# A change to a kernel

A Trainium2 kernel in Tile. Each change is traced through the code before it is run; then its result is given, and at the end why.

## The inputs

From the reference program:

~~~python
D_MODEL = 1024
BATCH = 1
SEQ = 1024
DEPTH = 1
A_GROUPS = 4
A_GROUP_DIM = 128
A_WIDTH = A_GROUPS * A_GROUP_DIM
A_CHUNK = 128
DN_HEADS = 4
DN_HEAD_DIM = 128
DN_WIDTH = DN_HEADS * DN_HEAD_DIM
DN_CONV = 5
DN_CHUNK = 64
MLA_HEADS = 4
MLA_Q_RANK = 384
MLA_KV_RANK = 256
MLA_NOPE = 128
MLA_ROPE = 64
MLA_V = 128
MLA_WIDTH = MLA_HEADS * MLA_V
ROPE_THETA = 10000.0
Q_BLOCK = 128
MAX_POS_OFFSET = 4096
N_BRANCH = 3
BRANCH_WIDTH = 512
D_FF = 2816
FFN_CONV = 3
RMS_EPS = 1e-6
LN_EPS = 1e-5
IN_SIZES = (2 * A_WIDTH, 3 * DN_WIDTH, DN_WIDTH, 2 * DN_HEADS, 2 * DN_HEADS,
            MLA_Q_RANK, MLA_KV_RANK, MLA_ROPE, N_BRANCH * D_MODEL)
N_IN = 2 * A_WIDTH + 3 * DN_WIDTH + DN_WIDTH + 4 * DN_HEADS + MLA_Q_RANK + MLA_KV_RANK + MLA_ROPE + N_BRANCH * D_MODEL
kernel_name = "hybrid_gmlp_deltanet_mla_encoder"
_first_inputs = setup_inputs
_narrow_inputs = setup_inputs
~~~

The reference program's inputs, by name, type and shape:

~~~text
x: float32 [1, 1024, 1024]
c: float32 [1, 1024]
positions: int32 [1, 1024]
w_ada: float32 [1, 1024, 6144]
b_ada: float32 [1, 6144]
norm_w: float32 [1, 4, 1024]
w_in: float32 [1, 1024, 6864]
b_gate: float32 [1, 3, 1024]
a_ln_w: float32 [1, 512]
a_ln_b: float32 [1, 512]
a_w_sp: float32 [1, 4, 128, 128]
a_b_sp: float32 [1, 4, 128]
dn_conv_w: float32 [1, 5, 1536]
dn_a_log: float32 [1, 2, 4]
dn_dt_bias: float32 [1, 2, 4]
dn_o_norm_w: float32 [1, 128]
mla_q_norm_w: float32 [1, 384]
mla_kv_norm_w: float32 [1, 256]
mla_w_uq: float32 [1, 384, 768]
mla_w_ukv: float32 [1, 256, 1024]
w_branch: float32 [1, 3, 512, 1024]
w_o: float32 [1, 1024, 1024]
ffn_w_up: float32 [1, 1024, 5632]
ffn_conv_w: float32 [1, 3, 5632]
ffn_conv_b: float32 [1, 5632]
ffn_w_down: float32 [1, 2816, 1024]
~~~

## The kernel

This version passes the check below. Parts that the changes do not touch are left out, as marked.

~~~python
import math
from contextlib import ExitStack
from itertools import chain
import numpy as np
import concourse.bass as bass
import concourse.tile as tile
from concourse import mybir
from concourse.masks import make_identity
F32 = mybir.dt.float32
F32R = mybir.dt.float32r
F16 = mybir.dt.float16
I32 = mybir.dt.int32
# ... lines 13 to 15 left out
PSUM = bass.MemoryType.PSUM
DRAM = bass.MemoryType.DRAM
P = 128
D = 1024
S = 1024
KT = D // P
NH = 4
DFF = 2816
# ... lines 24 to 26 left out
def prep(inp):
# ... lines 28 to 44 left out
    cols = [g * P for g in range(4)]
# ... lines 46 to 85 left out
class InOrder:
    def __init__(self, tc, eng):
        self.tc, self.eng, self.last = tc, eng, None
    def __getattr__(self, name):
        def call(*args, **kw):
            ins = getattr(self.eng, name)(*args, **kw)
            if self.last is not None:
                info = mybir.DependencyInfo(mybir.DependencyClass.NoSync, mybir.DependencyReason.DATA)
                self.tc.add_manual_dep(ins.ins, self.last, info, reason="order")
# ... lines 95 to 97 left out
class Tensor:
    def __init__(self, nc, tc):
        self.nc, self.tc, self.kept, self.last, self.t = nc, tc, False, None, 0.0
    def queue(self, ins, moving, passes):
        if self.kept and self.last is not None:
            info = mybir.DependencyInfo(mybir.DependencyClass.NoSync, mybir.DependencyReason.DATA)
            self.tc.add_manual_dep(ins.ins, self.last, info, reason="order")
# ... lines 105 to 107 left out
    def matmul(self, out, w, x, **kw):
        self.queue(self.nc.tensor.matmul(out, w, x, **kw), x, 4 if x.dtype == F32 else 1)
    def transpose(self, out, x, ident):
        self.queue(self.nc.tensor.transpose(out, x, ident), ident, 2)
def build(nc, tc, I, out, dbg=None, stop=None):
    V, A, G, SY = nc.vector, nc.scalar, nc.gpsimd, nc.sync
    T = Tensor(nc, tc)
    main = ExitStack()
    def pool(es, name, bufs=1, side="left", space=None):
        kw = dict(name=name, bufs=bufs)
        if space is not None:
            kw["space"] = space
        else:
            kw["side"] = side
        if space != DRAM:
            kw["reuse_waits"] = "tile"
        return es.enter_context(tc.tile_pool(**kw))
# ... lines 125 to 128 left out
    dram = pool(main, "dram", space=DRAM)
    def ctile(name, shape, dt=F32, src=None):
# ... lines 131 to 134 left out
    def r32(t):
        return t.bitcast(F32)
    def split(hi, lo, src, eng=None, keep=False):
        ins = A.copy(hi, src)
        if keep:
            tc.keep_in_program_order(ins)
        (eng or V).tensor_tensor(lo, src, r32(hi), op=ALU.subtract)
    def mm3(ps, wh, wl, xh, xl, start, stop):
        T.matmul(ps, wh, xh, start=start, stop=False)
        T.matmul(ps, wh, xl, start=False, stop=False)
        T.matmul(ps, wl, xh, start=False, stop=stop)
    ident = ctile("ident", [P, P])
# ... lines 147 to 162 left out
    psE = ExitStack()
    ps_mm = pool(psE, "ps_mm0", 8, space=PSUM)
# ... lines 165 to 173 left out
    def w_split(pl, src, shape, tag, bufs=2, rawbufs=2, parts=1, keep=False, raw=None):
        if raw is None:
            raw = pl.tile(shape, F32, tag=tag + "r", name=tag + "r", bufs=rawbufs)
# ... lines 177 to 185 left out
    with ExitStack() as es:
        xp = pool(es, "sx", side="right")
        tp = pool(es, "s0", side="right")
# ... lines 189 to 191 left out
        T.kept = True
# ... lines 193 to 195 left out
        junk = tp.tile([P, D], F32, tag="hf", name="junk", bufs=2)
        xs = []
        for t in range(KT):
            xs.append(xp.tile([P, D], F32, tag="x", name="x", bufs=6))
# ... lines 200 to 212 left out
            pt = ps_mm.tile([P, 512], F32, tag="mm", name="cb")
# ... lines 214 to 229 left out
            pts = [ps_mm.tile([P, 512], F32, tag="mm", name="xT") for _ in range(2)]
# ... lines 231 to 239 left out
        def nl_mm(t, k, ps, w, n):
            tk = slice(t * P, (t + 1) * P)
            wh, wl = [m[:, min(k, m.shape[1] - 1), :] for m in w]
# ... lines 243 to 249 left out
        def nl_tile():
            return ps_mm.tile([P, 512], F32, tag="mm", name="nl")
        nls = [nl_tile() for _ in range(KT)]
        mods = tp.tile([P, 2 * KT], F32, tag="mods", name="mods")
        raws, wn0 = [], []
        def wn_hi(k):
            raws.append(tp.tile([P, 480], F32, tag="wnr", name="wnr", bufs=2))
            SY.dma_start(raws[k], I["w_nl"][k])
            wn0.append([tp.tile([P, 1, 480], F32R, tag=f"wn{m}", name=f"wn{m}", bufs=3) for m in "hl"])
# ... lines 259 to 274 left out
            f = tp.tile([P, S], F32, tag="hf", name="hf", bufs=2)
# ... lines 276 to 285 left out
        T.kept = False
    def proj_t(f, evac):
        for _ in proj_steps(load_t(f), evac):
# ... lines 289 to 291 left out
    def proj_steps(w, evac):
        wh, wl = w
        for hf in range(2):
            ps = ps_mm.tile([P, 512], F32, tag="mm", name="pj")
# ... lines 296 to 313 left out
    def stile(name, shape, src=None):
# ... lines 315 to 323 left out
    lnb, gg = stile("lnb", [P, 8, 8]), stile("gg", [P, 8, 8])
# ... lines 325 to 328 left out
    A.activation(az, az, AF.Exp, scale=-1.0)
    tc.keep_in_program_order(A.activation(al_b, al_b, AF.Exp))
    A.activation(az, az, AF.Ln, bias=one1)
    V.scalar_tensor_tensor(az, zz, 0.0, az, op0=ALU.max, op1=ALU.add)
# ... lines 333 to 335 left out
    pt = ps_mm.tile([P, 512], F32, tag="mm", name="gps")
# ... lines 337 to 341 left out
    V.tensor_tensor(GLb, Gc, lnb, op=ALU.add)
# ... lines 343 to 348 left out
    psE = ExitStack()
    ps_mm = pool(psE, "ps_mm", 2, space=PSUM)
# ... lines 351 to 354 left out
    def ctile2(name, shape, dt=F32, src=None):
# ... lines 356 to 369 left out
    def dtile(tag, shape, dt=F32, bufs=1):
        return dp.tile(shape, dt, tag=tag, name=tag, bufs=bufs)
# ... lines 372 to 374 left out
    def conv_silu(h, which):
        w = dn_conv[:, h, which, :]
        raw = []
# ... lines 378 to 454 left out
            at = dtile("at", [P, 4, P], bufs=4)
# ... lines 456 to 573 left out
        V.tensor_scalar(ssq, ssq, RMS_EPS, None, op0=ALU.add)
# ... lines 575 to 585 left out
        V.tensor_tensor(o2, oss, oss, op=ALU.mult)
        V.tensor_tensor(so, so, o2, op=ALU.mult)
        V.tensor_scalar(so, so, 1.0 / (P * P), RMS_EPS, op0=ALU.mult, op1=ALU.add)
        G.tensor_tensor(so, so, mhalf[:, 0:8], op=ALU.pow)
        V.tensor_tensor(so, so, oss, op=ALU.mult)
        V.tensor_scalar(so, so, float(P) ** -0.5, None, op0=ALU.mult)
        for eng, n in ((V, 0), (G, 4)):
# ... lines 593 to 596 left out
        for hf in range(2):
# ... lines 598 to 610 left out
        def squares(src, n, keep=None):
# ... lines 612 to 631 left out
        for nm in ("Gp", "nGp", "rowL", "negr", "kds"):
# ... lines 633 to 652 left out
        for hf in range(2):
# ... lines 654 to 664 left out
        for hf in range(2):
# ... lines 666 to 678 left out
        for hf in range(2):
# ... lines 680 to 691 left out
    T.kept = True
# ... lines 693 to 699 left out
    for _ in fill:
        pass
    T.kept = False
# ... lines 703 to 713 left out
    gt2w = late.tile([P, D], F32, tag="gt2w", name="gt2w")
# ... lines 715 to 727 left out
    ADAB = 4
# ... lines 729 to 768 left out
    with ExitStack() as es:
        tp = pool(es, "sa", side="right")
# ... lines 771 to 782 left out
        for c in range(2):
            raw = vN[:, :, c * 256 : c * 256 + 256]
# ... lines 785 to 789 left out
        for c in range(2):
            for t in range(KT):
                ps = ps_mm.tile([P, 512], F32, tag="mm", name="av")
                tk = slice(t * P, (t + 1) * P)
                for k in range(KT):
                    wh, wl = wv[2 * c + k // 4]
# ... lines 796 to 826 left out
        for _ in range(8):
            next(zg[0], None)
        for g in range(4):
            u = us[g]
            for m in "hl":
                (oah if m == "h" else oal).append(ab.tile([P, S], F32R, tag=f"oa{m}{g}", name=f"oa{m}{g}"))
            if g % 2 == 0:
                ada_step()
            for hf in range(2):
# ... lines 836 to 841 left out
                sl = slice(hf * 512, hf * 512 + 512)
                V.tensor_tensor(mf, mf, u[:, sl], op=ALU.mult)
                split(oah[g][:, sl], oal[g][:, sl], mf)
                for _ in range(3):
                    if next(zg[0], 0) == 0:
                        next(zg[1], None)
        for z in zg:
            for _ in z:
                pass
    obp = pool(abE, "obp", side="right")
    obh = [obp.tile([P, S], F32R, tag=f"obh{k}", name=f"obh{k}") for k in range(4)]
    obl = [obp.tile([P, S], F32R, tag=f"obl{k}", name=f"obl{k}") for k in range(4)]
    xp = pool(abE, "xc", side="right")
    xc = []
    ssq = xp.tile([P, KT, 2], F32, tag="ssq", name="ssq")
    def c_norm(t, pl, jpl):
        x = pl.tile([P, 640], F32, tag="xc", name="xc", bufs=2)
        SY.dma_start(x, nl_d[t * P : (t + 1) * P, 16:656])
        junk = jpl.tile([P, 512], F32, tag="adaw", name="cj", bufs=ADAB if jpl is adp else 1)
        A.activation(junk[:, 0:384], x[:, 0:384], AF.Square, accum_out=ssq[:, t, 0:1])
        A.activation(junk[:, 0:256], x[:, 384:640], AF.Square, accum_out=ssq[:, t, 1:2])
        V.tensor_scalar(ssq[:, t, 0:1], ssq[:, t, 0:1], 1.0 / 384, RMS_EPS, op0=ALU.mult, op1=ALU.add)
        V.tensor_scalar(ssq[:, t, 1:2], ssq[:, t, 1:2], 1.0 / 256, RMS_EPS, op0=ALU.mult, op1=ALU.add)
        G.tensor_tensor(ssq[:, t, :], ssq[:, t, :], mhalf[:, 0:2], op=ALU.pow)
        V.tensor_scalar(x[:, 0:384], x[:, 0:384], ssq[:, t, 0:1], None, op0=ALU.mult)
        V.tensor_scalar(x[:, 384:640], x[:, 384:640], ssq[:, t, 1:2], None, op0=ALU.mult)
        xc.append(x)
    if True:
        for h in range(NH):
            z = (*zs, u0, zs[0])[h]
            if h >= 2:
# ... lines 873 to 875 left out
                for _ in z_steps(zs[1], h, z):
# ... lines 877 to 879 left out
            split(obh[h], obl[h], z)
            dump("obf", z, lambda x: x[h])
            dump("oaf", r32(oah[h]), lambda x: x[h])
    for _ in ada_it:
        pass
    inE.close()
    psE.close()
    pre = [w_split(wbp, I["w_br"][n, 0], [P, 4, P], "wb") for n in range(2)]
    psE = ExitStack()
    ps_mm = pool(psE, "ps_mm2", 6, space=PSUM)
    ps_dn = pool(psE, "ps_dn2", 2, space=PSUM)
    acc_d = dram.tile([KT, P, S], F32, tag="acc_d", name="acc_d")
    x1_d = dram.tile([S, D], F32, tag="x1_d", name="x1_d")
    peE = ExitStack()
# ... lines 894 to 900 stand in the diff
    clo = [cp.tile([P, S], F32R, tag=f"clo{k}", name=f"clo{k}") for k in range(5)]
    scE = ExitStack()
    tp = pool(scE, "sc")
    cs = tp.tile([P, 2, KT, 32], F32, tag="cs", name="cs")
    cw = tp.tile([P, 5], F32, tag="cw", name="cw")
    def rope(o1, o2, x1, x2, co, si, shape, tag, nb):
        ta = tp.tile(shape, F32, tag=tag + "a", name=tag + "a", bufs=nb)
        tb = tp.tile(shape, F32, tag=tag + "b", name=tag + "b", bufs=nb)
        V.tensor_tensor(o1, x1, co, op=ALU.mult)
        V.tensor_tensor(ta, x2, si, op=ALU.mult)
        V.tensor_tensor(o2, x2, co, op=ALU.mult)
        V.tensor_tensor(tb, x1, si, op=ALU.mult)
        G.tensor_tensor(o1, o1, ta, op=ALU.subtract)
        G.tensor_tensor(o2, o2, tb, op=ALU.add)
    def c_tab():
# ... lines 916 to 931 left out
        V.tensor_scalar(kn, kn, MAGIC, None, op0=ALU.add)
        V.tensor_scalar(kn, kn, MAGIC, None, op0=ALU.subtract)
        rest = 2 * math.pi
        for bits in (5, 10, 20, None):
            cc = rest if bits is None else math.floor(rest * 2**bits) / 2**bits
            rest -= cc
            V.scalar_tensor_tensor(cs, kn, -cc, cs, op0=ALU.mult, op1=ALU.add)
        V.tensor_scalar(cs[:, 0], cs[:, 0], math.pi / 2, None, op0=ALU.add)
        PIF = 3.1415925
        V.tensor_scalar(cs, cs, PIF, -PIF, op0=ALU.min, op1=ALU.max)
        A.activation(cs, cs, AF.Sin)
        cos, sin = cs[:, 0], cs[:, 1]
# ... lines 944 to 953 stand in the diff
            pb = ps_dn.tile([P, 512], F32, tag="dn", name="kpB")
# ... lines 955 to 963 stand in the diff
        cos, sin = cs[:, 0], cs[:, 1]
        for t in (2, 3):
            c_norm(t, tp, tp)
        wh, wl = w_split(tp, I["w_qp"], [P, 3, 256], "wqp", bufs=1, rawbufs=1, keep=True)
        yield LATC[2], None
        todo = []
        def to_head(n2, tk):
            pt = ps_dn.tile([P, 512], F32, tag="dn", name="qpT")
            for h in range(NH):
                T.transpose(pt[:, h * P : (h + 1) * P], r32(n2)[:, h].rearrange("p a c -> p (a c)"), ident)
            A.copy(qp[:, :, tk], pt.rearrange("p (h c) -> p h c", h=NH))
        for half in range(2):
            sl = slice(half * 512, half * 512 + 512)
            for k in range(5):
                pt = ps_dn.tile([P, 512], F32, tag="dn", name="cT")
                for j in range(4):
                    T.transpose(pt[:, j * P : (j + 1) * P], xc[half * 4 + j][:, k * P : (k + 1) * P], ident)
                A.activation(chi[k][:, sl], pt, AF.Copy, scale=cw[:, k : k + 1])
                V.scalar_tensor_tensor(clo[k][:, sl], pt, cw[:, k : k + 1], r32(chi[k])[:, sl], op0=ALU.mult, op1=ALU.subtract)
                yield LATC[4], None
            if half == 0:
                for t in range(4, KT):
                    c_norm(t, tp if t > 5 else xp, tp)
            for t in range(half * 4, half * 4 + 4):
                ps = ps_mm.tile([P, 512], F32, tag="mm", name="qpe")
                tk = slice(t * P, (t + 1) * P)
                for k in range(3):
                    mm3(ps[:, 0:256], chi[k][:, tk], clo[k][:, tk], wh[:, k, :], wl[:, k, :], k == 0, k == 2)
# ... lines 992 to 997 left out
                A.copy(n2[:, :, 0, :], rq)
                V.tensor_tensor(n2[:, :, 1, :], rq, r32(n2)[:, :, 0, :], op=ALU.subtract)
                todo.append((n2, tk))
                yield LATC[5], None
                if len(todo) > 1:
                    to_head(*todo.pop(0))
            yield LATC[3] if half == 0 else LATC[8], None
# ... lines 1005 to 1007 left out
    def load_up(pl, n, k, gb=3, wpl=None, raw=None):
        w = w_split(wpl or wbp, I["w_br"][n, k], [P, 4, P], "wb", raw=raw)
        return w, load_gate(pl, n, k, gb)
    def load_gate(pl, n, k, gb=3):
        g = pl.tile([P, S], F32, tag="g", name="g", bufs=gb)
# ... lines 1013 to 1015 left out
    def up_half(w, ps, xh, xl, hf):
        wh, wl = w
        for kt in range(4):
            for wt, x in ((wh, xh), (wh, xl), (wl, xh)):
                T.matmul(ps, wt[:, kt, :], x[kt][:, hf * 512 : hf * 512 + 512],
                         start=(kt == 0 and wt is wh and x is xh), stop=(kt == 3 and wt is wl))
                yield
    def up_steps(w, g, xh, xl):
        wh, wl = w
        pss = [ps_mm.tile([P, 512], F32, tag="mm", name="up") for _ in range(2)]
        for kt in range(4):
            for wt, x in ((wh, xh), (wh, xl), (wl, xh)):
                for hf in range(2):
                    T.matmul(pss[hf], wt[:, kt, :], x[kt][:, hf * 512 : hf * 512 + 512],
                             start=(kt == 0 and wt is wh and x is xh), stop=(kt == 3 and wt is wl))
# ... lines 1031 to 1033 left out
        for _ in it:
            pass
    def up_end(g, pss):
        for hf in range(2):
# ... lines 1038 to 1044 left out
        held = None
# ... lines 1046 to 1056 left out
    T.kept = True
# ... lines 1058 to 1062 left out
    for _ in fill:
        pass
    T.kept = False
    scE.close()
    suE.close()
    abE.close()
    wbE.close()
    kvE = ExitStack()
    kv = pool(kvE, "kv", side="right")
    def kvtile(nm):
        return kv.tile([P, S], F32R, tag="kv", name=nm, bufs=16)
    qoE = ExitStack()
    qo = pool(qoE, "qo", side="right")
    def qtile(nm):
        return qo.tile([P, S], F32R, tag="qo", name=nm, bufs=10)
    qnT, knT, vv = [], [], []
    with ExitStack() as es:
        tp = pool(es, "sh")
        def projc(src, kts, oh, ol, tag):
            wh, wl = w_split(tp, src, [P, len(kts), P], tag, bufs=1, rawbufs=1)
            for hf in range(2):
                sl = slice(hf * 512, hf * 512 + 512)
                ps = ps_mm.tile([P, 512], F32, tag="mm", name="pc")
                for n, k in enumerate(kts):
                    mm3(ps, wh[:, n, :], wl[:, n, :], chi[k][:, sl], clo[k][:, sl], n == 0, n == len(kts) - 1)
                split(oh[:, sl], ol[:, sl], ps)
        for h in range(NH):
            q2 = (qtile("qnh"), qtile("qnl"))
            projc(I["w_qn"][h], (0, 1, 2), q2[0], q2[1], "wqn")
            qnT.append(q2)
            k2 = (kvtile("knh"), kvtile("knl"))
            projc(I["w_kn"][h], (3, 4), k2[0], k2[1], "wkn")
            knT.append(k2)
            if h % 2 == 0:
                v2 = [[kvtile("vv").rearrange("p (t c) -> p t c", t=4) for _ in range(2)] for _ in range(2)]
                wh, wl = w_split(tp, I["w_v"][h // 2], [P, 2, 256], "wvv", bufs=1, rawbufs=1)
                for t in range(KT):
                    ps = ps_mm.tile([P, 512], F32, tag="mm", name="vv")
                    tk = slice(t * P, (t + 1) * P)
                    for n in range(2):
                        mm3(ps[:, 0:256], chi[3 + n][:, tk], clo[3 + n][:, tk], wh[:, n, :], wl[:, n, :], n == 0, n == 1)
                    split(v2[0][t // 4][:, t % 4, :], v2[1][t // 4][:, t % 4, :], ps[:, 0:256])
                vv.append(v2)
    cE.close()
    psE.close()
    psE = ExitStack()
    ps_s = pool(psE, "ps_s", 2, space=PSUM)
    ps_t = pool(psE, "ps_t", 2, space=PSUM)
    ps_o = pool(psE, "ps_o", 2, space=PSUM)
    och, ocl = [], []
    scale = 192.0 ** -0.5
    mpE = ExitStack()
    wbc = pool(mpE, "wbc", side="right")
    sm = pool(mpE, "sm", side="right")
    first = []
    with ExitStack() as es:
        tp = pool(es, "sat")
        def scores(u, pns):
            h, qb = u // 8, u % 8
            tk = slice(qb * P, (qb + 1) * P)
            ps = ps_s.tile([P, S], F32, tag="s", name="s")
            for hf in range(2):
                sl = slice(hf * 512, hf * 512 + 512)
                o = ps[:, sl]
                T.matmul(o, qnT[h][0][:, tk], knT[h][0][:, sl], start=True, stop=False)
# ... lines 1128 to 1134 stand in the diff
            V.tensor_scalar(mx[:, 0:1], mx[:, 0:1], -scale, None, op0=ALU.mult)
            pn = tp.tile([P, S], F32, tag="pn", name="pn", bufs=4)
            A.activation(pn, ps, AF.Exp, bias=mx[:, 0:1], scale=scale, accum_out=mx[:, 1:2])
            V.reciprocal(mx[:, 1:2], mx[:, 1:2])
            V.tensor_scalar(pn, pn, mx[:, 1:2], None, op0=ALU.mult)
            pns.append(pn)
        def av_steps(u, pth, ptl):
            h, sl = u // 8, slice((u % 8) * P, (u % 8) * P + 256)
            vh, vl = vv[h // 2]
            vs = slice((h % 2) * P, (h % 2) * P + P)
            po = ps_o.tile([P, 512], F32, tag="o", name="po")
            for kt in range(KT):
                mm3(po[:, 0:256], vh[kt // 4][:, kt % 4, vs], vl[kt // 4][:, kt % 4, vs], pth[:, kt, :], ptl[:, kt, :], kt == 0, kt == KT - 1)
                if kt % 3 == 2:
                    yield
            split(och[h][:, sl], ocl[h][:, sl], po[:, 0:256])
        NU = NH * 8
        nxt, av = [], iter(())
        T.kept = True
        for u in range(2):
            drain(scores(u, nxt))
        for u in range(0, NU, 2):
            if u % 8 == 0:
                och.append(qtile("och"))
                ocl.append(qtile("ocl"))
# ... lines 1160 to 1166 left out
            for b in range(2):
                for hf in range(2):
                    next(fill, None)
                    pt = ps_t.tile([P, 512], F32, tag="t", name="pT")
                    for j in range(4):
                        T.transpose(pt[:, j * P : (j + 1) * P], cur[b][:, (hf * 4 + j) * P : (hf * 4 + j + 1) * P], ident)
                    os_ = (slice(None), slice(hf * 4, hf * 4 + 4), slice(b * P, b * P + P))
                    p4 = pt.rearrange("p (j c) -> p j c", j=4)
                    A.copy(pth[os_], p4)
                    V.tensor_tensor(ptl[os_], p4, r32(pth)[os_], op=ALU.subtract)
# ... lines 1177 to 1179 left out
        for k in range(2):
            raw = kv.tile([P, D], F32, tag="wor", name="wbr")[:, 0:512].rearrange("p (k c) -> p k c", k=4)
            w, g = load_up(sm, 2, k, 2, wbc, raw)
            first.append((w, g, ps_s.tile([P, S], F32, tag="s", name="upc")))
        halves = [[up_half(w, ps[:, hf * 512 : hf * 512 + 512], och, ocl, hf) for w, g, ps in first] for hf in range(2)]
        for it in (halves[0][0], av, halves[0][1], *halves[1]):
            drain(it)
        T.kept = False
        first = [(g, [ps[:, 0:512], ps[:, 512:S]]) for w, g, ps in first]
        for g, pss in first:
            up_end(g, pss)
    peE.close()
    psE.close()
    psE = ExitStack()
    ps_mm = pool(psE, "ps_mm3", 6, space=PSUM)
    ps_dn = pool(psE, "ps_dn3", 2, space=PSUM)
    bigE = ExitStack()
    big = pool(bigE, "big")
    def big_tile(nm):
        return big.tile([P, 4, 512], F32R, tag="big", name=nm, bufs=8)
    def btiles(nm):
        ts = [[big_tile(nm) for _ in range(2)] for _ in range(2)]
        return [[ts[m][k // 4][:, k % 4, :] for k in range(KT)] for m in range(2)]
    mg = [btiles("mg"), btiles("mg")]
    wo = [None] * KT
    def load_wo(k):
        wo[k] = [kvtile("wo") for _ in range(2)]
        raw = kv.tile([P, D], F32, tag="wor", name="wor")
        SY.dma_start(raw, I["w_o"][k])
        split(wo[k][0], wo[k][1], raw)
    for k in range(5):
        load_wo(k)
    acE = ExitStack()
    ap = pool(acE, "ac", side="right")
    acs = [qo.tile([P, S], F32, tag="qo", name="ac", bufs=10) for _ in range(2)]
    gs = [first[0][0], first[1][0], ap.tile([P, S], F32, tag="g2", name="g")]
    def load_c(k):
        g = gs[k % 3]
        SY.dma_start(g, gt_d[2 * KT + k])
        w = w_split(wbc, I["w_br"][2, k], [P, 4, P], "wb", raw=ap.tile([P, 4, P], F32, tag="wbr", name="wbr", bufs=2))
# ... lines 1220 to 1223 left out
    ahead = [load_c(2)]
    for k in range(KT):
        ac = acs[k % 2]
        if k < 2:
            g = first[k][0]
        else:
            if k < KT - 1:
                ahead.append(load_c(k + 1))
            w, g = ahead.pop(0)
# ... lines 1233 to 1235 left out
        if k < KT - 1:
            G.tensor_tensor(g, g, ac, op=ALU.add)
        for hf in range(2):
            if k == KT - 1:
                sl = slice(hf * 512, hf * 512 + 512)
                V.tensor_tensor(g[:, sl], g[:, sl], ac[:, sl], op=ALU.add)
            split(mg[hf][0][k], mg[hf][1][k], g[:, hf * 512 : hf * 512 + 512])
        if k + 2 < KT:
            SY.dma_start(ac, acc_d[k + 2])
        dump("mgf", g, lambda x: x[k])
    acE.close()
    mpE.close()
# ... lines 1248 to 1286 stand in the diff
    def h2_tile(t, pts):
        hf_, c_ = t // 4, slice((t % 4) * P, (t % 4) * P + P)
        for n, pt in enumerate(pts):
            for j in range(4):
                k = n * 4 + j
                T.transpose(pt[:, j * P : (j + 1) * P], x1[t][:, k * P : (k + 1) * P], ident)
            for j in range(4):
                k = n * 4 + j
                o, i_ = F[hf_][:, k, c_], pt[:, j * P : (j + 1) * P]
                if n == 0:
                    A.activation(o, i_, AF.Identity, bias=sh2[:, k : k + 1], scale=sm2[:, k : k + 1])
# ... lines 1298 to 1345 stand in the diff
                if t == 4:
                    for nm in ("B11", "B21"):
                        x_op(nm)
                    for u in range(4):
# ... lines 1350 to 1490 stand in the diff
            c["x"] = dw.tile([P, D], F32, tag="xr", name="x1r", bufs=3)
            SY.dma_start(c["x"], x1_d[tk, :])
# ... lines 1493 to 1506 stand in the diff
                A.dma_start(out[tk, sl], xt[:, sl])
        if (gr, t) != (1, 3):
# ... lines 1509 to 1520 stand in the diff
            for ts in ((0, 1), (2, 3)):
                for f in range(3):
# ... lines 1523 to 1529 stand in the diff
                for hf in range(2):
                    down_mm(gr, f, t, hf)
            get(1)
        for t in range(4):
            c = {}
            for hf in range(2):
# ... lines 1536 to 1545 stand in the diff
    main.close()
def kernel(**inputs):
    import concourse.bacc as bacc
    from concourse.bass_utils import run_bass_kernel_spmd
    arrays = prep(inputs)
    nc = bacc.Bacc("TRN2", target_bir_lowering=False, num_devices=1, dynamic_dma_scratch_size=2048)
    aps = {k: nc.dram_tensor(k, a.shape, mybir.dt.from_np(a.dtype), kind="ExternalInput").ap() for k, a in arrays.items()}
    out = nc.dram_tensor("out", (S, D), F32, kind="ExternalOutput").ap()
# ... lines 1554 to 1556 left out
    return r.results[0]["out"].reshape(1, S, D)
~~~

## The check

Each version is built for the chip and then run in the instruction-level simulator with its race detector on. The run must end, and the outputs must be finite and agree with the reference within bounds. A version can fail by a data race, a semaphore race, a deadlock, NaN or inf, wrong values, a read of memory that it has not written, or a refusal by the build. The simulator fills memory that was never written with NaN and refuses most reads of bytes that still belong to an earlier tile. Tile gives a tile its slot at its first write; tiles of one tag take their slots in the order in which the code first writes them, while other ready work may be reordered; a deadlock over slots is found when the kernel is built. The race detector takes semaphore waits and drains, with what follows from them, as order. Queue order serves between TensorE's matmuls and transposes, except in the row-tile case below; on another engine it does not order a compute instruction's write after an earlier compute instruction's read, whatever the distance. It also counts as data races, when nothing orders them, two engines on one PSUM bank and 32-partition quadrant, reads included; two matmuls from different row tiles of one tiling mode into one bank and quadrant; and two Pool instructions in which different Q7 cores both read or both write the same 16 partitions, the cores being counted from each operand's start partition. A wait on an engine's compute instruction covers its earlier compute instructions. Most reads of SBUF or PSUM bytes last written under another tensor's name are refused, padding included.

## Change 1, to the kernel above

~~~diff
--- before.py
+++ after.py
@@ -894,7 +894,7 @@
     pe = pool(peE, "pe")
     qp = pe.tile([P, NH, S], F32R, tag="qp", name="qp")
     kpa = pe.tile([P, S], F32R, tag="kpa", name="kpa")
-    kpb = pe.tile([64, S], F32R, tag="kpb", name="kpb")
+    kpb = pe.tile([P, S], F32R, tag="kpb", name="kpb")
     cE = ExitStack()
     cp = pool(cE, "cp")
     chi = [cp.tile([P, S], F32R, tag=f"chi{k}", name=f"chi{k}") for k in range(5)]
@@ -944,10 +944,11 @@
         rk = tp.tile([P, KT, 64], F32, tag="rk", name="rk")
         rope(rk[:, :, 0:32], rk[:, :, 32:64], kr[:, :, 0:32], kr[:, :, 32:64], cos, sin, [P, KT, 32], "rk", 1)
         kn2 = tp.tile([P, KT, 2, 64], F32R, tag="kn2", name="kn2")
-        kl2 = tp.tile([P, KT, 64], F32R, tag="kl2", name="kl2")
+        kl2 = tp.tile([P, KT, 2, 64], F32R, tag="kl2", name="kl2")
         A.copy(kn2[:, :, 0, :], rk)
         A.copy(kn2[:, :, 1, :], rk)
-        V.tensor_tensor(kl2, rk, r32(kn2)[:, :, 0, :], op=ALU.subtract)
+        for n in range(2):
+            V.tensor_tensor(kl2[:, :, n, :], rk, r32(kn2)[:, :, 0, :], op=ALU.subtract)
         yield LATC[0], None
         for hf in range(2):
             pa = ps_dn.tile([P, 512], F32, tag="dn", name="kpA")
@@ -955,9 +956,9 @@
             for j in range(4):
                 t = hf * 4 + j
                 T.transpose(pa[:, j * P : (j + 1) * P], r32(kn2)[:, t].rearrange("p a c -> p (a c)"), ident)
-                T.transpose(pb[0:64, j * P : (j + 1) * P], r32(kl2)[:, t, :], ident)
+                T.transpose(pb[:, j * P : (j + 1) * P], r32(kl2)[:, t].rearrange("p a c -> p (a c)"), ident)
             A.copy(kpa[:, hf * 512 : hf * 512 + 512], pa)
-            A.copy(kpb[:, hf * 512 : hf * 512 + 512], pb[0:64, :])
+            A.copy(kpb[:, hf * 512 : hf * 512 + 512], pb)
             yield LATC[1], None
         done["CK"] = T.t
     def c_prep():
@@ -1128,7 +1129,7 @@
                 T.matmul(o, qnT[h][0][:, tk], knT[h][1][:, sl], start=False, stop=False)
                 T.matmul(o, qnT[h][1][:, tk], knT[h][0][:, sl], start=False, stop=False)
                 T.matmul(o, qp[:, h, tk], kpa[:, sl], start=False, stop=False)
-                T.matmul(o, qp[0:64, h, tk], kpb[:, sl], start=False, stop=True)
+                T.matmul(o, qp[:, h, tk], kpb[:, sl], start=False, stop=True)
                 yield
             mx = tp.tile([P, 2], F32, tag="mx", name="mx", bufs=4)
             V.tensor_reduce(mx[:, 0:1], ps, axis=AX.X, op=ALU.max)
@@ -1248,39 +1249,42 @@
     qoE.close()
     NF = DFF // P
     g_d = dram.tile([NF, P, S], F32, tag="g_d", name="g_d")
+    NF = DFF // P
+    g_d = dram.tile([NF, P, S], F32, tag="g_d", name="g_d")
     wuE = ExitStack()
     wup = pool(wuE, "wup")
     fE = ExitStack()
+    x1b = pool(fE, "x1b")
     fp = pool(fE, "fp")
     x1E = ExitStack()
     x1p = pool(x1E, "x1p", side="right")
     tp = pool(x1E, "so", side="right")
-    x1 = [None] * KT
+    x1, xts, wo_ps = [None] * KT, [None] * KT, [None] * KT
     F = [fp.tile([P, KT, 512], F32, tag=f"F{hf}", name=f"F{hf}") for hf in range(2)]
-    def wo_tile(t):
-        tk = slice(t * P, (t + 1) * P)
+    def wo_mm(t):
         hf_, c_ = t // 4, slice((t % 4) * P, (t % 4) * P + P)
-        xt = tp.tile([P, D], F32, tag="xt", name="xt", bufs=2)
-        SY.dma_start(xt, I["x"][tk, :])
-        x1[t] = x1p.tile([P, D], F32, tag="x1", name="x1", bufs=2)
-        pss = [ps_mm.tile([P, 512], F32, tag="mm", name="y") for _ in range(2)]
+        xts[t] = tp.tile([P, D], F32, tag="xt", name="xt")
+        SY.dma_start(xts[t], I["x"][t * P : (t + 1) * P, :])
+        wo_ps[t] = [ps_mm.tile([P, 512], F32, tag="mm", name="y") for _ in range(2)]
         for hf in range(2):
             sl = slice(hf * 512, hf * 512 + 512)
             for k in range(KT):
-                mm3(pss[hf], mg[hf_][0][k][:, c_], mg[hf_][1][k][:, c_], wo[k][0][:, sl], wo[k][1][:, sl], k == 0, k == KT - 1)
-        junk = x1[t]
+                mm3(wo_ps[t][hf], mg[hf_][0][k][:, c_], mg[hf_][1][k][:, c_], wo[k][0][:, sl], wo[k][1][:, sl], k == 0, k == KT - 1)
+    def wo_norm(t):
+        xt, pss = xts[t], wo_ps[t]
+        x1[t] = (x1b if t % 2 else x1p).tile([P, D], F32, tag="x1", name="x1")
         s2 = tp.tile([P, 4], F32, tag="s2", name="s2", bufs=4)
-        for hf in range(2):
-            A.activation(junk[:, hf * 512 : hf * 512 + 512], pss[hf], AF.Square, accum_out=s2[:, hf : hf + 1])
+        halves = [slice(hf * 512, hf * 512 + 512) for hf in range(2)]
+        for hf, sl in enumerate(halves):
+            A.activation(x1[t][:, sl], pss[hf], AF.Square, accum_out=s2[:, hf : hf + 1])
         V.tensor_tensor(s2[:, 0:1], s2[:, 0:1], s2[:, 1:2], op=ALU.add)
         V.tensor_scalar(s2[:, 0:1], s2[:, 0:1], 1.0 / D, RMS_EPS, op0=ALU.mult, op1=ALU.add)
         G.tensor_tensor(s2[:, 0:1], s2[:, 0:1], mhalf[:, 0:1], op=ALU.pow)
-        for hf in range(2):
-            sl = slice(hf * 512, hf * 512 + 512)
+        for hf, sl in enumerate(halves):
             V.scalar_tensor_tensor(x1[t][:, sl], pss[hf], s2[:, 0:1], gt1w[:, sl], op0=ALU.mult, op1=ALU.mult)
         V.tensor_tensor(xt, x1[t], xt, op=ALU.add)
-        G.dma_start(x1_d[tk, :], xt)
-        A.activation(junk, xt, AF.Square, accum_out=s2[:, 2:3])
+        G.dma_start(x1_d[t * P : (t + 1) * P, :], xt)
+        A.activation(x1[t], xt, AF.Square, accum_out=s2[:, 2:3])
         V.tensor_scalar(s2[:, 2:3], s2[:, 2:3], 1.0 / D, RMS_EPS, op0=ALU.mult, op1=ALU.add)
         G.tensor_tensor(s2[:, 2:3], s2[:, 2:3], mhalf[:, 0:1], op=ALU.pow)
         V.tensor_scalar(x1[t], xt, s2[:, 2:3], None, op0=ALU.mult)
@@ -1298,48 +1302,82 @@
                 else:
                     V.tensor_scalar(o, i_, sm2[:, k : k + 1], sh2[:, k : k + 1], op0=ALU.mult, op1=ALU.add)
     X = {}
-    def x_op(nm, pl=None, tag=None):
-        X[nm] = [(pl.tile([P, 4, 512], F32R, tag=f"{tag}{m}", name=f"{nm}{m}") if pl else big_tile(f"{nm}{m}")) for m in "hl"]
+    def x_op(nm, pl=None):
+        X[nm] = [(pl.tile([P, 4, 512], F32R, tag=f"{nm}{m}", name=f"{nm}{m}") if pl else big_tile(f"{nm}{m}")) for m in "hl"]
     def x_split(nm, cols, src, eng=None):
         split(X[nm][0][:, :, cols], X[nm][1][:, :, cols], src, eng)
-    raws = {}
+    raws, W = {}, {}
     def up_load(p):
+        if p >= NF:
+            return
         r = []
         for f in (p, NF + p):
-            r.append(wup.tile([P, KT, P], F32, tag="wur", name="wur", bufs=3))
+            r.append(wup.tile([P, KT, P], F32, tag="wur", name="wur", bufs=4))
             SY.dma_start(r[-1], I["w_up"][f])
         raws[p] = r
         o = [wup.tile([P, KT, P], F32R, tag="wu1", name=f"wu1{m}", bufs=4) for m in "hl"]
         split(o[0], o[1], r[0])
-        return {"A11": [x[:, 0:4, :] for x in o], "A12": [x[:, 4:8, :] for x in o]}
-    def up_sums(p, w):
+        W[p] = {"A11": [x[:, 0:4, :] for x in o], "A12": [x[:, 4:8, :] for x in o]}
+    def sums_32(p):
+        if p >= NF:
+            return
+        r1, r2 = raws[p]
+        s32 = wus.tile([P, KT, P], F32, tag="s32", name="s32")
+        p3, p2 = s32[:, 0:4, :], s32[:, 4:8, :]
+        V.tensor_tensor(p3, r1[:, 0:4, :], r2[:, 0:4, :], op=ALU.add)
+        V.tensor_tensor(p2, p3, r2[:, 4:8, :], op=ALU.add)
+        o = [wus.tile([P, KT, P], F32R, tag="wu32", name=f"wu32{m}", bufs=4) for m in "hl"]
+        split(o[0], o[1], s32)
+        W[p]["P3"], W[p]["P2"] = ([x[:, n * 4 : n * 4 + 4, :] for x in o] for n in range(2))
+        if p >= 2:
+            W[p]["p2"] = p2
+    def sums_14(p):
+        if p >= NF:
+            return
         r1, r2 = raws.pop(p)
-        a11, a12, a21, a22 = r1[:, 0:4, :], r1[:, 4:8, :], r2[:, 0:4, :], r2[:, 4:8, :]
-        pl = sp = wus
-        s32 = sp.tile([P, KT, P], F32, tag="s32", name="s32")
-        s14 = sp.tile([P, KT, P], F32, tag="s14", name="s14")
-        p3, p2, p1, p4 = s32[:, 0:4, :], s32[:, 4:8, :], s14[:, 0:4, :], s14[:, 4:8, :]
-        V.tensor_tensor(p3, a11, a21, op=ALU.add)
-        G.tensor_tensor(p1, a21, a22, op=ALU.add)
-        V.tensor_tensor(p2, a11, p1, op=ALU.add)
-        G.tensor_tensor(p4, a12, p2, op=ALU.add)
-        o = {}
-        for nm, src, shape, eng in (("32", s32, [P, KT, P], V), ("14", s14, [P, KT, P], G), ("22", a22, [P, 4, P], V)):
-            o[nm] = [pl.tile(shape, F32R, tag="wu" + nm, name=f"wu{nm}{m}", bufs=4 if nm != "14" else 2) for m in "hl"]
-            split(o[nm][0], o[nm][1], src, eng)
-        w["P3"], w["P2"] = ([x[:, n * 4 : n * 4 + 4, :] for x in o["32"]] for n in range(2))
-        w["P1"], w["P4"] = ([x[:, n * 4 : n * 4 + 4, :] for x in o["14"]] for n in range(2))
-        w["A22"] = o["22"]
-    def prod(ps, w, x, start):
+        s14 = wuq.tile([P, KT, P], F32, tag="s14", name="s14")
+        G.tensor_tensor(s14[:, 0:4, :], r2[:, 0:4, :], r2[:, 4:8, :], op=ALU.add)
+        p2 = W[p].pop("p2", None)
+        if p2 is None:
+            p2 = s14[:, 4:8, :]
+            G.tensor_tensor(p2, r1[:, 0:4, :], s14[:, 0:4, :], op=ALU.add)
+        G.tensor_tensor(s14[:, 4:8, :], r1[:, 4:8, :], p2, op=ALU.add)
+        a22 = [wus.tile([P, 4, P], F32R, tag="wu22", name=f"wu22{m}", bufs=4) for m in "hl"]
+        split(a22[0], a22[1], r2[:, 4:8, :])
+        W[p]["A22"] = a22
+        o = [wuq.tile([P, KT, P], F32R, tag="wu14", name=f"wu14{m}", bufs=2) for m in "hl"]
+        for n, nm in enumerate(("P1", "P4")):
+            sl = slice(n * 4, n * 4 + 4)
+            split(o[0][:, sl, :], o[1][:, sl, :], s14[:, sl, :], G)
+            W[p][nm] = [x[:, sl, :] for x in o]
+    def prod(ps, w, x, start, cols=slice(0, 512)):
         for k in range(4):
-            wh, wl, xh, xl = w[0][:, k, :], w[1][:, k, :], x[0][:, k, :], x[1][:, k, :]
-            T.matmul(ps, wh, xh, start=start and k == 0, stop=False, skip_group_check=True)
-            T.matmul(ps, wh, xl, start=False, stop=False, skip_group_check=True)
-            T.matmul(ps, wl, xh, start=False, stop=k == 3, skip_group_check=True)
+            wh, wl, xh, xl = w[0][:, k, :], w[1][:, k, :], x[0][:, k, cols], x[1][:, k, cols]
+            T.matmul(ps[:, cols], wh, xh, start=start and k == 0, stop=False, skip_group_check=True)
+            T.matmul(ps[:, cols], wh, xl, start=False, stop=False, skip_group_check=True)
+            T.matmul(ps[:, cols], wl, xh, start=False, stop=k == 3, skip_group_check=True)
+    def t_ops(cols):
+        f11, f21, f12, f22 = F[0][:, 0:4, cols], F[0][:, 4:8, cols], F[1][:, 0:4, cols], F[1][:, 4:8, cols]
+        V.tensor_tensor(f11, f11, f12, op=ALU.subtract)
+        V.tensor_tensor(f12, f22, f12, op=ALU.subtract)
+        yield
+        x_split("T3", cols, f12)
+        yield
+        V.scalar_tensor_tensor(f12, f11, -1.0, f22, op0=ALU.mult, op1=ALU.subtract)
+        x_split("T2", cols, f12)
+        yield
+        x_split("T1", cols, f11, G)
+        yield
+        V.scalar_tensor_tensor(f21, f12, -1.0, f21, op0=ALU.mult, op1=ALU.subtract)
+        x_split("T4", cols, f21)
+        yield
+        x_split("B22", cols, f22, G)
+        yield
     T.kept = True
-    W = {}
     for t in range(KT):
-        wo_tile(t)
+        wo_mm(t)
+        if t < KT - 1:
+            wo_norm(t)
         if t > 0:
             h2_tile(t - 1, [ps_dn.tile([P, 512], F32, tag="dn", name="x1T") for _ in range(2)])
             if t <= 4:
@@ -1350,141 +1388,187 @@
                         for n, nm in enumerate(("B11", "B21")):
                             x_split(nm, slice(u * P, u * P + P), F[0][:, n * 4 : n * 4 + 4, u * P : u * P + P], G if n else V)
         if t == 5:
-            W = {p: up_load(p) for p in range(2)}
+            for p in range(2):
+                up_load(p)
+    ta, tb = t_ops(slice(0, 384)), t_ops(slice(384, 512))
+    next(ta)
+    wo_norm(KT - 1)
     psE.close()
     psE = ExitStack()
     ps_u = pool(psE, "ps_u", space=PSUM)
     uA = [ps_u.tile([P, S], F32, tag=f"uA{n}", name="uA") for n in range(2)]
     uB = [ps_u.tile([P, S], F32, tag=f"uB{n}", name="uB") for n in range(2)]
     half = (slice(0, 512), slice(512, S))
-    def first(p):
+    m7s = {}
+    parts = (slice(0, 384), slice(384, 512))
+    def m1(p):
+        if p >= NF:
+            return
         a, b = uA[p % 2][:, half[1]], uA[p % 2][:, half[0]]
         if p < 2:
             T.matmul(b, W[p]["A11"][0][:, 0, :], X["B11"][0][:, 0, :], start=True, stop=True, skip_group_check=True)
         prod(a, W[p]["A11"], X["B11"], True)
         A.copy(b, a)
-    def second(p):
+    def m2(p):
         prod(uA[p % 2][:, half[0]], W[p]["A12"], X["B21"], False)
-    first(0)
-    second(0)
-    first(1)
-    hxE = ExitStack()
-    def t_ops(cols, sums, n):
-        f11, f21, f12, f22 = F[0][:, 0:4, cols], F[0][:, 4:8, cols], F[1][:, 0:4, cols], F[1][:, 4:8, cols]
-        t3, t1, t2, t4 = (sums.tile([P, 4, n], F32, tag=f"t{k}", name=f"t{k}") for k in (3, 1, 2, 4))
-        V.tensor_tensor(t3, f22, f12, op=ALU.subtract)
-        x_split("T3", cols, t3)
-        V.tensor_tensor(t1, f11, f12, op=ALU.subtract)
-        V.scalar_tensor_tensor(t2, t1, -1.0, f22, op0=ALU.mult, op1=ALU.subtract)
-        x_split("T2", cols, t2)
-        x_split("T1", cols, t1, G)
-        V.scalar_tensor_tensor(t4, t2, -1.0, f21, op0=ALU.mult, op1=ALU.subtract)
-        x_split("T4", cols, t4)
-        x_split("B22", cols, f22, G)
-    h2_tile(KT - 1, [uB[0][:, half[0]], uB[0][:, half[1]]])
-    second(1)
+    def m7_part(p, cols):
+        prod(uB[p % 2][:, half[0]], W[p]["P3"], X["T3"], cols.start == 0, cols)
+    def m7_copy(p):
+        m7s[p] = tg.tile([P, 512], F32, tag="m7", name="m7", bufs=2)
+        A.copy(m7s[p], uB[p % 2][:, half[0]])
+    def m7(p):
+        if p < NF:
+            m7_part(p, slice(0, 512))
+            m7_copy(p)
+    def m6_part(p, cols):
+        prod(uA[p % 2][:, half[1]], W[p]["P2"], X["T2"], False, cols)
+    def e_add(p):
+        V.tensor_tensor(uB[p % 2][:, half[0]], uA[p % 2][:, half[1]], m7s[p], op=ALU.add)
+    def m6(p):
+        m6_part(p, slice(0, 512))
+        e_add(p)
+    def m5(p):
+        a, d = uA[p % 2][:, half[1]], uB[p % 2][:, half[1]]
+        prod(a, W[p]["P1"], X["T1"], False)
+        V.tensor_tensor(d, a, m7s.pop(p), op=ALU.add)
+    def m3(p):
+        prod(uB[p % 2][:, half[0]], W[p]["A22"], X["T4"], False)
+    def m4(p):
+        prod(uA[p % 2][:, half[1]], W[p]["P4"], X["B22"], False)
+        del W[p]
+    m1(0)
+    m2(0)
+    m1(1)
+    m2(1)
     x1E.close()
     kvE.close()
+    hxE = ExitStack()
     hx = pool(hxE, "hx", side="right")
-    tsE = ExitStack()
-    sums = pool(tsE, "sums", side="right")
     for nm in ("T3", "T2"):
         x_op(nm)
     for nm in ("T1", "T4", "B22"):
-        x_op(nm, hx, nm)
-    t_ops(slice(0, 384), sums, 384)
-    t_ops(slice(384, 512), sums, P)
-    tsE.close()
+        x_op(nm, hx)
+    wus = pool(hxE, "wus", side="right")
+    next(ta)
+    sums_32(0)
+    next(ta)
+    sums_32(1)
+    next(ta)
+    h2_tile(KT - 1, [uB[1][:, half[0]], uB[1][:, half[1]]])
+    for n in range(3):
+        next(tb)
+    for pt in parts[:1]:
+        for p in range(2):
+            m7_part(p, pt)
+        for p in range(2):
+            m6_part(p, pt)
+    next(tb)
+    next(ta)
+    next(tb)
+    next(ta)
+    next(tb)
     fE.close()
-    epE = ExitStack()
-    ep = pool(epE, "ep")
     ffE = ExitStack()
-    wus = pool(ffE, "wus", side="right")
     tg = pool(ffE, "sg")
     fcw = tg.tile([P, 44, 3], F32, tag="fcw", name="fcw")
     SY.dma_start(fcw, I["f_conv"])
     V.tensor_scalar(fcw[:, NF : 2 * NF, :], fcw[:, NF : 2 * NF, :], -1.0, None, op0=ALU.mult)
     fcb = tg.tile([P, 44], F32, tag="fcb", name="fcb")
     SY.dma_start(fcb, I["f_cb"])
-    m7s = {}
-    def third(p):
-        e = uB[p % 2][:, half[0]]
-        prod(e, W[p]["P3"], X["T3"], True)
-        m7s[p] = tg.tile([P, 512], F32, tag="m7", name="m7", bufs=2)
-        A.copy(m7s[p], e)
-    def fourth(p):
-        a, e = uA[p % 2][:, half[1]], uB[p % 2][:, half[0]]
-        prod(a, W[p]["P2"], X["T2"], False)
-        V.tensor_tensor(e, a, m7s[p], op=ALU.add)
-    def fifth(p):
-        a, d = uA[p % 2][:, half[1]], uB[p % 2][:, half[1]]
-        prod(a, W[p]["P1"], X["T1"], False)
-        V.tensor_tensor(d, a, m7s.pop(p), op=ALU.add)
-    def last_two(p):
-        prod(uB[p % 2][:, half[0]], W[p]["A22"], X["T4"], False)
-        prod(uA[p % 2][:, half[1]], W[p]["P4"], X["B22"], False)
-        del W[p]
+    wuq = pool(ffE, "wuq")
     def conv(f, ps):
         o = tg.tile([P, S], F32, tag="cv", name="cv", bufs=3)
         A.activation(o, ps, AF.Identity, bias=fcb[:, f : f + 1], scale=fcw[:, f, 1:2])
         V.scalar_tensor_tensor(o[:, 1:S], ps[:, 0 : S - 1], fcw[:, f, 0:1], o[:, 1:S], op0=ALU.mult, op1=ALU.add)
         V.scalar_tensor_tensor(o[:, 0 : S - 1], ps[:, 1:S], fcw[:, f, 2:3], o[:, 0 : S - 1], op0=ALU.mult, op1=ALU.add)
         return o
+    cb = {}
+    def second_row(p):
+        cb[p] = conv(NF + p, uB[p % 2])
     def gated(p):
         a = conv(p, uA[p % 2])
         A.activation(a, a, AF.Silu)
-        b = conv(NF + p, uB[p % 2])
-        V.tensor_tensor(a, a, b, op=ALU.mult)
+        V.tensor_tensor(a, a, cb.pop(p), op=ALU.mult)
         A.dma_start(g_d[p], a)
-    def prep(p):
-        if p < NF:
-            if p not in W:
-                W[p] = up_load(p)
-            up_sums(p, W[p])
     for p in range(2):
-        prep(p)
-    third(0)
-    fourth(0)
-    third(1)
-    fifth(0)
-    last_two(0)
+        m7_part(p, parts[1])
+        m7_copy(p)
+    sums_14(0)
+    for p in range(2):
+        m6_part(p, parts[1])
+        e_add(p)
+    m5(0)
+    sums_14(1)
+    m5(1)
+    m3(0)
+    second_row(0)
+    m4(0)
     gated(0)
-    prep(2)
-    fourth(1)
-    fifth(1)
-    last_two(1)
+    up_load(2)
+    sums_32(2)
+    m3(1)
+    second_row(1)
+    m7(2)
+    sums_14(2)
+    m4(1)
     gated(1)
-    prep(3)
+    m1(2)
+    up_load(3)
+    sums_32(3)
     for p in range(2, NF):
-        first(p)
-        third(p)
-        fourth(p)
-        second(p)
-        fifth(p)
-        last_two(p)
+        m6(p)
+        m7(p + 1)
+        m2(p)
+        m5(p)
+        m1(p + 1)
+        m3(p)
+        second_row(p)
+        m4(p)
+        sums_14(p + 1)
         gated(p)
-        prep(p + 2)
+        up_load(p + 2)
+        sums_32(p + 2)
+    steps = {}
+    def down_raw(gr, f, graw):
+        raw = wup.tile([P, D], F32, tag="wur", name="wdr", bufs=4)
+        SY.dma_start(raw, I["w_dn"][f])
+        SY.dma_start(graw, g_d[f][:, gr * 512 : gr * 512 + 512])
+        return raw
+    def early_steps(n):
+        for f in range(n):
+            graw = tg.tile([P, 512], F32, tag="m7", name="gr", bufs=2)
+            raw = down_raw(0, f, graw)
+            w = big_tile("wd")
+            wd = [w[:, m * 2 : m * 2 + 2, :].rearrange("p a c -> p (a c)") for m in range(2)]
+            if f % 2 == 0:
+                g = big_tile("gg")
+            gg_ = [g[:, (f % 2) * 2 + m, :] for m in range(2)]
+            split(gg_[0], gg_[1], graw, G)
+            split(wd[0], wd[1], raw)
+            steps[0, f] = wd, gg_
+    EARLY = 5
+    early_steps(EARLY)
     ffE.close()
     hxE.close()
+    psE.close()
+    psE = ExitStack()
+    ps_y = pool(psE, "ps_y", space=PSUM)
+    banks = [ps_y.tile([P, 512], F32, tag=f"y{n}", name="y") for n in range(8)]
+    ys = [[banks[n], banks[n + 1]] for n in (0, 4, 6, 2)]
     dnE = ExitStack()
     dw = pool(dnE, "dw", side="right")
-    ys = [uA[0], uB[0], uA[1], uB[1]]
-    steps = {}
     def down_step(gr, f):
-        raw = wup.tile([P, D], F32, tag="wur", name="wdr", bufs=3)
-        SY.dma_start(raw, I["w_dn"][f])
         graw = dw.tile([P, 512], F32, tag="gr", name="gr", bufs=4)
-        SY.dma_start(graw, g_d[f][:, gr * 512 : gr * 512 + 512])
-        pl, n = (ep, 1) if (gr, f) == (0, 0) else (dw, 6)
-        wd = [pl.tile([P, D], F32R, tag=f"wd{m}", name=f"wd{m}", bufs=n) for m in "hl"]
-        gg_ = [pl.tile([P, 512], F32R, tag=f"g{m}", name=f"g{m}", bufs=n) for m in "hl"]
+        raw = down_raw(gr, f, graw)
+        wd = [dw.tile([P, D], F32R, tag=f"wd{m}", name=f"wd{m}", bufs=6) for m in "hl"]
+        gg_ = [dw.tile([P, 512], F32R, tag=f"g{m}", name=f"g{m}", bufs=6) for m in "hl"]
         split(gg_[0], gg_[1], graw)
         split(wd[0], wd[1], raw, G if f % 3 == 2 else V)
         steps[gr, f] = wd, gg_
     def down_mm(gr, f, t, hf):
         wd, g = steps[gr, f]
         tk = slice(t * P, (t + 1) * P)
-        mm3(ys[t][:, half[hf]], g[0][:, tk], g[1][:, tk], wd[0][:, half[hf]], wd[1][:, half[hf]], f == 0, f == NF - 1)
+        mm3(ys[t][hf], g[0][:, tk], g[1][:, tk], wd[0][:, half[hf]], wd[1][:, half[hf]], f == 0, f == NF - 1)
     def finish(gr, t, hf, c):
         tk = slice((gr * 4 + t) * P, (gr * 4 + t + 1) * P)
         if hf == 0:
@@ -1493,14 +1577,14 @@
             c["o"] = dw.tile([P, D], F32, tag="yo", name="yo", bufs=3)
             c["s"] = dw.tile([P, 2], F32, tag="s3", name="s3", bufs=4)
         xt, o, s2 = c["x"], c["o"], c["s"]
-        A.activation(o[:, half[hf]], ys[t][:, half[hf]], AF.Square, accum_out=s2[:, hf : hf + 1])
+        A.activation(o[:, half[hf]], ys[t][hf], AF.Square, accum_out=s2[:, hf : hf + 1])
         if hf == 0:
             return
         V.tensor_tensor(s2[:, 0:1], s2[:, 0:1], s2[:, 1:2], op=ALU.add)
         V.tensor_scalar(s2[:, 0:1], s2[:, 0:1], 1.0 / D, RMS_EPS, op0=ALU.mult, op1=ALU.add)
         G.tensor_tensor(s2[:, 0:1], s2[:, 0:1], mhalf[:, 0:1], op=ALU.pow)
-        for sl in half:
-            V.scalar_tensor_tensor(o[:, sl], ys[t][:, sl], s2[:, 0:1], gt2w[:, sl], op0=ALU.mult, op1=ALU.mult)
+        for n, sl in enumerate(half):
+            V.scalar_tensor_tensor(o[:, sl], ys[t][n], s2[:, 0:1], gt2w[:, sl], op0=ALU.mult, op1=ALU.mult)
         for sl in half:
             V.tensor_tensor(xt[:, sl], xt[:, sl], o[:, sl], op=ALU.add)
             if (gr, t) == (1, 3):
@@ -1509,12 +1593,11 @@
             A.dma_start(out[tk, :], xt)
     LAST = NF - 4
     order = [(gr, f) for gr in range(2) for f in range(NF)]
-    ahead = iter(order)
+    ahead = iter(order[EARLY:])
     def get(n):
         for _ in range(n):
             if (o := next(ahead, None)) is not None:
                 down_step(*o)
-    get(5)
     for gr in range(2):
         f0 = 0
         if gr == 0:
@@ -1523,7 +1606,8 @@
                     for t in ts:
                         for hf in range(2):
                             down_mm(gr, f, t, hf)
-            get(3)
+                    if ts[0] == 0:
+                        get(1)
             f0 = 3
         for f in range(f0, LAST):
             for t in range(4):
@@ -1536,10 +1620,10 @@
                 for f in range(LAST, NF):
                     down_mm(gr, f, t, hf)
                 finish(gr, t, hf, c)
-        get(4 if gr == 0 else 0)
+            if gr == 0:
+                get(1)
     T.kept = False
     dnE.close()
-    epE.close()
     wuE.close()
     bigE.close()
     psE.close()
~~~

### Trace

1. Hunks in order.
 - `kpb` goes from `[64, S]` to `[P, S]`, F32R.
 - `kl2` becomes `[P, KT, 2, 64]`, filled by two V ops.
 - The `pb` transpose and copy cover 128 partitions.
 - The last score matmul contracts over 128 rows.
 - `NF` and `g_d` are stated twice (DRAM tag `g_d`).
 - `wo_tile` splits into `wo_mm` and `wo_norm`; `xt` is one slot; `x1` alternates between `x1b` (left, fE) and `x1p` (right, x1E).
 - `x_op` takes its tag from the name; `wur` has 4 slots; sums are split into `sums_32` (pool `wus`) and `sums_14` (pool `wuq`: `s14` 1 slot, `wu14` 2 slots).
 - `prod` takes columns; `t_ops` is an in-place generator over `F`.
 - m1 to m7 replace first..last_two, with a new prologue and loop order on `uA`/`uB`, 8 banks.
 - `early_steps` uses `big` and `m7` slots; `ps_y` has 8 one-bank tiles; the `get` counts change.

2. Scores. `kn2` holds k-hi twice and `n2` holds q-hi then q-lo, so `qp` is [qhi; qlo] on 128 rows. Does the wider product change the value wrongly? `for n in range(2)` writes both halves of `kl2` with k-lo, so the new term is qlo·klo, which belongs to the exact product. `pb` is fully written by four 128-column transposes before the copy. Closed.

3. `g_d` twice. The first tile has no accessor. All later `g_d[p]` name the second. Closed.

4. `xt` and `x1` slots. t=0: `x1[0]` in x1p; t=1: `x1[1]` in x1b, then `h2_tile(0)` reads `x1[0]`; t=2: `x1[2]` takes x1p after that read. t=7: `x1[7]` takes x1b, whose `x1[5]` was read by `h2_tile(5)` at t=6. `x1E.close()` precedes `h2_tile(KT - 1)`, but `x1[7]` is odd and lives in x1b, under fE, closed later. `wo_norm(7)` precedes both `psE.close()` and `x1E.close()`. Closed.

5. Space in KiB per partition, the part that changes, in the norm phase. Before: big 64, wup 28, F 32, kv 68, x1 8, xt 8 = 208. After: 64+32+32+4+68+4+4 = 208. With fE still open in the new prologue: 64+32+36, hx 48, wus 28 = 208 = 212992 B. The passing up phase held 64+28+48+12+40 = 192 KiB plus 17120 B = 213728 B, beside the same constants. The new peak is lower. Closed.

6. `t_ops` arithmetic and count. f11←f11−f12 = t1; f12←f22−f12 = t3, split; then f12←−t1−f22 = t2; f21←−t2−f21 = t4. B11 and B21 were split from `F[0]` at t=4, before the overwrite. Columns 0:384 of `F[1]` are tiles 4, 5 and 6, written by `h2_tile(6)` before the first `next(ta)`. Six yields; ta is advanced 1+3+2 = 6 times and tb 3+3 = 6. No StopIteration.

7. Written bits. `m7_part(p, parts[0])` has start true at k=0. The Trainium skill's PSUM page says this clears bits over the whole 2 KiB bank and sets them for the written columns. So columns 384:512 have clear bits, and `m7_part(p, parts[1])` with start false overwrites at k=0 and then adds. This also covers the transposes left in `uB[1]`. For `b` in `m1`, the p<2 matmul sets the bits of all 512 columns, and `A.copy` does not touch them. Closed.

8. `wur`, `wu1`, `wu32`, `s32`. `up_load(2)` reuses raws[0] after `sums_14(0)`, and `wu1` of 0 after `m2(0)`. `sums_32(2)` reuses `wu32` of 0 after `m6_part(0, parts[1])`. `s32` of 2 carries `p2` to `sums_14(2)`, and `sums_32(3)` comes after that. Middle trip p=10: `sums_14(11)` before `sums_32(12)`. Last trip p=21: calls with p≥22 return. Closed.

9. `m7s`: 2 slots. m7s[0] and m7s[1] are popped by `m5(0)` and `m5(1)`, before `m7(2)`. Trip p: m7s[p+1] is made while m7s[p] lives. Two suffice.

10. `wu14`: 2 slots. `o = [wuq.tile([P, KT, P], F32R, tag="wu14", name=f"wu14{m}", bufs=2) for m in "hl"]` takes both slots for one p. `W[p][nm] = [x[:, sl, :] for x in o]` makes P1 and P4 slices of the same two tiles. Readers are `m5(p)` for P1 and `m4(p)` for P4.
 Steady loop, p: `m5(p)`, `m4(p)`, then `sums_14(p + 1)`. The pair of p is fully read before the pair of p+1 is first written. Fine.
 Prologue: `sums_14(0)`, `m5(0)`, `sums_14(1)`, `m5(1)`, `m3(0)`, `second_row(0)`, `m4(0)`. Is pair 0 free when pair 1 is first written? Its readers are `m5(0)` and `m4(0)`, and `m4(0)` stands after `m5(1)`. So the first write of pair 1, the `A.copy` of the P1 half in `sums_14(1)`, waits for `m4(0)`.

11. Can `m4(0)` run ahead of `m5(1)`? `T.kept = True` was set before the wo loop and is cleared only after the down projection. `queue` does `self.tc.add_manual_dep(ins.ins, self.last, info, reason="order")`, so each TensorE instruction follows the one before it. The lines that update `self.last` are left out, but the printed test `self.last is not None` and the reason "order" make a chain of it. `m4(0)` therefore follows `m5(1)`. `m5(1)` reads `W[1]["P1"]`, written only after pair 1 has its slots. The circle: write of pair 1 → needs release of pair 0 → needs `m4(0)` → follows `m5(1)` → needs pair 1.
 Could the split by halves rescue it, since the P1 half of pair 0 is already read by `m5(0)`? The slot belongs to the whole tile, and its release depends on all accessors of that tile, P4's reader among them. The pool's `reuse_waits="tile"` names no finer unit. The halves order only the splits within one tile.
 Does the passing version meet it? There `last_two(0)` came before `fifth(1)`, though `up_sums(1)` was traced earlier; `fifth(0)` and `last_two(0)` did not depend on pair 1, so pair 0 drained. The new order puts `m5(1)` in front of `m4(0)`, which is what closes the circle.

12. `wu22`: 4 slots, two pairs; `sums_14(2)` needs pair 0 after `m3(0)`, which precedes it. `s14`: pair 1's sums wait only for the splits of 0. No second circle.

13. Early down steps: 5 `wd` and 3 `gg` make 8 `big` tiles. B11, B21, T3 and T2 have no reader after the loop. `graw` shares tag `m7`, both slots free after `m5(21)`. Closed.

14. `ps_y`: pairs (0,1), (4,5), (6,7), (2,3) cover 8 banks once each. `order[EARLY:]` starts at (0,5). At the end of gr 0, `get(1)` may wait for the slot of (0,18), whose last readers at t=3 need nothing from it. No circle.

15. Weighing. Arithmetic, bits, pool lifetimes and space hold. The one fault is `wu14`: two slots, one pair, with `m5(1)` queued before `m4(0)`. It follows from tensor order and slot count, not from timing, so every schedule meets it, and the build should find it before anything runs. The remaining doubt is whether slot reuse could be finer than a tile. The forecast is a deadlock over slots.

Verdict before the run: it deadlocks (chance of passing: 10 in 100).

### Result

The version deadlocked.

~~~text
DeadlockException: Deadlock detected!
Tile wu14h_13378 (needed by I-13380, InstTensorCopy from kernel.py::138) is waiting for a slot of tag 'wu14' of pool 'wuq' (bufs=2); all of that tag's slots are held by wu14h_13325, wu14l_13326.
Tile s14_13477 (needed by I-13478, InstTensorTensor from kernel.py::1339) is waiting for a slot of tag 's14' (without tag= or offset=, a tile's tag is its name) of pool 'wuq' (bufs=1); all of that tag's slots are held by s14_13370.
Tile wu22h_13480 (needed by I-13482, InstTensorCopy from kernel.py::138) is waiting for a slot of tag 'wu22' of pool 'wus' (bufs=4); all of that tag's slots are held by wu22h_13321, wu22h_13374, wu22l_13322, wu22l_13375.
Tile wur_13650 (needed by I-13651, InstDMACopy from kernel.py::1316) is waiting for a slot of tag 'wur' (without tag= or offset=, a tile's tag is its name) of pool 'wup' (bufs=4); all of that tag's slots are held by wur_13432, wur_13434, wur_13522, wur_13524.
Tile s32_13530 (needed by I-13531, InstTensorTensor from kernel.py::1327) is waiting for a slot of tag 's32' (without tag= or offset=, a tile's tag is its name) of pool 'wus' (bufs=1); all of that tag's slots are held by s32_13440.
If the tiles on a line above must be live at the same time, raise bufs= for their tag or give some of them another tag.
  line 1638, in kernel: with tile.TileContext(nc) as tc:
~~~

## Trying a fix

Steps 10 and 11 found it: wu14h_13378, pair 1, waits with bufs=2 for wu14h_13325 and wu14l_13326, pair 0, released only after m4(0), queued behind m5(1). The s14, wu22, wur and s32 lines queue behind. The repair must drain pair 0 before m5(1); reordering needs no space.

~~~diff
--- before.py
+++ after.py
@@ -1499,9 +1499,9 @@
         e_add(p)
     m5(0)
-    sums_14(1)
-    m5(1)
     m3(0)
     second_row(0)
     m4(0)
+    sums_14(1)
+    m5(1)
     gated(0)
     up_load(2)
~~~

With m3(0) and m4(0) before m5(1), every reader of pair 0 depends only on pair 0, so both wu14 slots come free for pair 1. Pair 2 waits for m4(1), which precedes m5(2). The products of p=0 keep their order, m7s still needs two slots, and space is unchanged. The remaining risk is a race or value fault later in the new up or down phase that the build stop hid. Chance of passing: 84 in 100.

The patched version passed the check.

The run confirms that draining pair 0 first ends the deadlock. The patch cures the fault, and gives up preparing pair 1 ahead of `m3(0)` and `m4(0)`. "must drain pair 0 before m5(1)" is too strong, since slots for both pairs, or P1 and P4 in tiles with tags of their own, would also break the circle. "depends only on pair 0" is false: `m4(0)` also reads `X["B22"]`. No hunk of change 1 was tested alone, and the patched version was not run on a chip.

## Why change 1 failed

The rule that decides the case is that a slot belongs to a whole tile until all accessors of that tile are done. It comes from Tile's release rule. P1 and P4 are slices of the same two tiles, so the early read of P1 frees nothing.

Before the change the prologue called `last_two(0)` before `fifth(1)`. Both products that read pair 0 therefore stood ahead of the first product that needed pair 1.

On a chip. The build stops while the instructions are being ordered, so no program exists and nothing reaches a chip.

The trace in hindsight. Steps 10 and 11 decided the case and hold. The run of change 1 also settles the doubt in step 15, whether reuse "could be finer than a tile": pair 0 stayed held although the reader of its P1 half came earlier. Step 11 rested on the left-out lines that update `self.last`; the printed dependency and the result bear it out. Step 12's "No second circle" holds, and the patched version's build, with the other tags unchanged, is consistent with it. That version's pass is consistent with the closures on arithmetic, bits, pool lifetimes and space, without testing each alone.

To carry over. When a software pipeline is reordered under a forced TensorE order, list for each tag the first write of the next group and the last reader of the group holding the slots. If a matmul that needs the new group is queued before that last reader, the order deadlocks even when the steady loop needs only one group's slots. Give the tag slots for both groups, move the last reader ahead, or put parts that are read at different times in tiles with tags of their own.
